# A change to a kernel

A Trainium2 kernel in raw Bass. Each change is traced through the code before it is run; then its result is given, and at the end why.

## The inputs

From the reference program:

~~~python
D_MODEL = 1024
BATCH = 1
SEQ = 256
DEPTH = 2
BRANCH_W = D_MODEL // 2
N_BRANCH = 3
SB_HDIM = 64
SB_HEADS = BRANCH_W // SB_HDIM
SB_QBLOCK = 128
MB_HDIM = 64
MB_HEADS = BRANCH_W // MB_HDIM
MB_BLOCK = 256
MB_TOPK = 3
MB_QCHUNK = 16
ROPE_THETA = 500000.0
ROPE_DIM = MB_HDIM // 4
ML_HEADS = 4
ML_HDIM = BRANCH_W // ML_HEADS
ML_CHUNK = 64
CONV_W = 4
N_GROUPS = 4
EXPERTS_PER_GROUP = 8
N_EXPERTS = N_GROUPS * EXPERTS_PER_GROUP
EXPERT_TOPK = 2
D_EXPERT = D_MODEL // 4
RMS_EPS = 1e-6
P_IN = 10 * BRANCH_W + 2 * ML_HEADS + N_BRANCH * D_MODEL
kernel_name = "hybrid_sb_moba_mlstm_hmoe"
_drawn_inputs = setup_inputs
def setup_inputs(seed: int = 0) -> dict:
    key = jax.random.key(seed)
    ks = jax.random.split(key, 20)
    def nrm(k, shape, scale):
        return jax.random.normal(k, shape, jnp.float32) * scale
    x = nrm(ks[0], (BATCH, SEQ, D_MODEL), 1.0)
    start = jax.random.randint(ks[1], (BATCH,), 0, 4096, dtype=jnp.int32)
    positions = (start[:, None] + jnp.arange(SEQ, dtype=jnp.int32)[None, :]).astype(jnp.int32)
    norm1_g = 1.0 + nrm(ks[2], (DEPTH, D_MODEL), 0.02)
    w_in = nrm(ks[3], (DEPTH, D_MODEL, P_IN), D_MODEL ** -0.5)
    qn_g = 1.0 + nrm(ks[4], (DEPTH, MB_HDIM), 0.02)
    kn_g = 1.0 + nrm(ks[5], (DEPTH, MB_HDIM), 0.02)
    conv_w = nrm(ks[6], (DEPTH, CONV_W, 2 * BRANCH_W), CONV_W ** -0.5)
    i_bias = nrm(ks[7], (DEPTH, ML_HEADS), 0.1)
    f_bias = jnp.linspace(3.0, 6.0, ML_HEADS, dtype=jnp.float32)[None, :] + nrm(ks[8], (DEPTH, ML_HEADS), 0.1)
    ml_gate_b = jnp.concatenate([i_bias, f_bias], axis=-1)
    w_branch = nrm(ks[9], (DEPTH, N_BRANCH, BRANCH_W, D_MODEL), BRANCH_W ** -0.5)
    w_out = nrm(ks[10], (DEPTH, D_MODEL, D_MODEL), D_MODEL ** -0.5)
    norm2_g = 1.0 + nrm(ks[11], (DEPTH, D_MODEL), 0.02)
    w_rg = nrm(ks[12], (DEPTH, D_MODEL, N_GROUPS), D_MODEL ** -0.5)
    b_rg = nrm(ks[13], (DEPTH, N_GROUPS), 0.01)
    w_re = nrm(ks[14], (DEPTH, D_MODEL, N_EXPERTS), D_MODEL ** -0.5)
    b_re = nrm(ks[15], (DEPTH, N_EXPERTS), 0.01)
    w1 = nrm(ks[16], (DEPTH, N_EXPERTS, D_MODEL, D_EXPERT), D_MODEL ** -0.5)
    w3 = nrm(ks[17], (DEPTH, N_EXPERTS, D_MODEL, D_EXPERT), D_MODEL ** -0.5)
    w2 = nrm(ks[18], (DEPTH, N_EXPERTS, D_EXPERT, D_MODEL), D_EXPERT ** -0.5)
    return {"x": x, "positions": positions, "norm1_g": norm1_g, "w_in": w_in,
            "qn_g": qn_g, "kn_g": kn_g, "conv_w": conv_w, "ml_gate_b": ml_gate_b,
            "w_branch": w_branch, "w_out": w_out, "norm2_g": norm2_g,
            "w_rg": w_rg, "b_rg": b_rg, "w_re": w_re, "b_re": b_re,
            "w1": w1, "w3": w3, "w2": w2}
def setup_inputs(seed=0):
    import zlib
    import numpy as np
    out = dict(_drawn_inputs(seed))
    spreads = {}
    factors = {'qn_g': 3.537, 'kn_g': 6.375, 'b_rg': 8.0, 'b_re': 6.714}
    for name, (base, spread) in spreads.items():
        noise = np.random.default_rng([zlib.crc32(name.encode()), seed]).standard_normal(out[name].shape)
        drawn = base * np.exp(spread * noise) if base else spread * noise
        out[name] = jnp.asarray(drawn.astype(out[name].dtype))
    for name, factor in factors.items():
        out[name] = (out[name] * factor).astype(out[name].dtype)
    return out
~~~

## The kernel

This version passes the check below. Parts that the changes do not touch are left out, as marked.

~~~python
from contextlib import ExitStack
import numpy as np
import concourse.bass as bass
from concourse import mybir
ALU = mybir.AluOpType
ACT = mybir.ActivationFunctionType
AX = mybir.AxisListType
F32 = mybir.dt.float32
F32R = mybir.dt.float32r
BF16 = mybir.dt.bfloat16
I32 = mybir.dt.int32
U32 = mybir.dt.uint32
P = 128
SEQ, D = 256, 1024
DEPTH = 2
NT = SEQ // P
NK = D // P
W = D // 2
# ... lines 19 to 27 left out
NG, NE, FE = 4, 32, D // 4
# ... lines 29 to 33 left out
SLOTS = 32
MAX_ROUNDS = SEQ // SLOTS
BATCH = 8
HALF = BATCH // 2
BATCHES = NE // BATCH
PAIRS = NE // 2
# ... lines 40 to 45 left out
TILES = P // SLOTS
# ... lines 47 to 50 left out
CHUNKS += [(f"g{i}", COL_GATE + i * CHUNK) for i in range(3 * D // CHUNK)]
INDEX = {name: i for i, (name, _) in enumerate(CHUNKS)}
BIG = [(n, c) for n, c in CHUNKS if n != "if"]
STREAM = [("in", c) for _, c in BIG] + [("branch", b) for b in range(3)] + [("out", n) for n in range(2)]
PLACE = {n: i for i, (n, _) in enumerate(BIG)}
# ... lines 56 to 92 left out
    def sb(self, name, shape, dt=F32):
        tile = self.nc.alloc_sbuf_tensor_at(name, shape, dt, offset=self.at)
        self.at += -(-int(np.prod(shape[1:])) * (2 if dt == BF16 else 4) // 32) * 32
        assert self.at <= self.end, (name, self.at, self.end)
        return tile
# ... lines 98 to 103 left out
def tensors(nc, ctx):
# ... lines 105 to 111 left out
    sb = whole.sb
    once_x = whole.again().sb("unit_over_x", [P, UNIT])
    t.x = sb("x_res", [P, NT, D])
# ... lines 115 to 118 left out
    t.fold, t.index, t.index_i = sb("fold", [P, SLOTS]), sb("index", [P, NE]), sb("index_i", [P, NE], I32)
    t.fold_two = sb("fold_two_matrices", [P, 2 * SLOTS])
    t.slot_no = sb("slot_no", [P, SLOTS])
# ... lines 122 to 137 left out
    sb = one.again().sb
    t.mbqk = sb("mb_qk", [P, 2, NT, W])
    t.sbk, t.sbv = sb("sb_kT", [P, NC, SEQ]), sb("sb_v", [P, NT, W])
    t.pre = sb("ml_pre_mb_qkT", [P, 2 * NC * (SEQ + 3)])
    t.mlqk = sb("ml_qk", [P, 2 * NC, SEQ])
    t.sbq = sb("sb_qT", [P, NC, SEQ])
    t.tri_strict = one.again().sb("tri_strict", [P, P])
    one_b = one.again()
    sb = one_b.sb
    units_one = sb("units_over_attention", [P, 4, UNIT])
    t.act1, t.u = sb("silu_h1", [P, 2, SLOTS]), sb("h3_weighted", [P, 2, SLOTS])
    t.lg = sb("logits", [P, NT, NR])
    t.gmax, t.gsum, t.gkmin = (sb(n, [P, NT]) for n in ("group_max", "group_sum", "group_key_min"))
    t.gexp, t.ohg, t.keyg = (sb(n, [P, NT, NG]) for n in ("group_exp", "group_pick", "group_key"))
    t.er, t.w1, t.w2 = (sb(n, [P, NT, NG]) for n in ("max_ratio", "first_w", "second_w"))
    t.oh1, t.oh2 = (sb(n, [P, NT, NE]) for n in ("first_pick", "second_pick"))
    t.tops, t.top_at = sb("top_logits", [P, NT, NG, EPG]), sb("top_places", [P, NT, NG, EPG], U32)
    t.A = sb("assigned", [P, NT, NE], BF16)
    t.most = sb("most_tokens", [P, 2])
    two = whole.part(73728)
    r = two.again()
    t.aT = [r.sb(f"xnT_{n}", [P, NK, SEQ], F32R) for n in ("high", "low")]
    branches = r.sb("branchT_parts", [P, 3, 2, NC, SEQ], F32R)
    t.brT = [branches[:, :, part] for part in range(2)]
    gates_at = r.at
    t.gates = r.sb("gates", [P, NC + 3 * NK, SEQ])
# ... lines 164 to 170 stand in the diff
    XT1 = r.sb("XT1", [P, NK, BATCH * SLOTS])
    t.wif, t.ifT = r.again().sb("w_if", [P, NK, SLOTS]), Region(nc, r.at + 1024, two.end).sb("if_by_feature", [P, SEQ])
    units_gate = r.sb("unit_over_gates", [P, UNIT])
# ... lines 174 to 180 stand in the diff
    t.xn_hi, t.xn_lo = ([first, second] for first, second in zip(xn_first, xn_second))
    units_split = split_buffers.sb("units_over_splits", [P, 6, UNIT])
    one_, split_ = ([b[:, i, :] for i in range(n)] for b, n in ((units_one, 4), (units_split, 6)))
    t.once = [once_y[:, :], once_XT1[:, :], once_selT[:, :], once_x[:, :]]
    t.ring = [one_[0], one_[2], one_[1], one_[3], units_branch[:, 0, :], units_branch[:, 1, :], t.ring_a[:, 2, :],
              units_gate[:, :], t.ring_a[:, 3, :], units_branch[:, 2, :], t.ring_a[:, 0, :], t.ring_a[:, 1, :]]
    t.ring += [split_[i] for i in (0, 3, 1, 4, 2, 5)]
    t.ring_a_at, t.split_at = [10, 11, 6, 8], 12
    three = whole.again()
    r = three.again()
    t.slot_i = r.sb("slot_no_i", [P, SLOTS], I32)
    t.trineg, t.negones = (r.sb(n, [P, P]) for n in ("trineg", "negones"))
    sb = three.again().sb
    t.ta, t.tb, t.tw = sb("attn_a", [P, 4, 384]), sb("attn_b", [P, 4, 384]), sb("attn_w", [P, 4, 384])
    r = three.again()
    t.softplus_hi, _, t.softplus_lo = (r.sb(n, [P, 4, 384], F32R) for n in ("softplus_high", "softplus_r", "softplus_low"))
    t.convw, t.convr = sb("conv_w", [P, 4 * 2 * NC]), sb("conv_rows", [4 * 2 * NC, P])
    sb = spare.sb
    t.qkg = sb("qk_gain", [P, 2, HD])
    t.mlb = sb("ml_bias", [P, 2 * ML_HEADS])
    t.hss, t.hrs = sb("head_sq", [P, 2, NT * HEADS]), sb("head_rstd", [P, 2, NT * HEADS])
    t.r4 = sb("rot_tmp", [P, 4, NT, HEADS, ROT])
    t.mxb, t.nmx, t.sums, t.rsum = (sb(n, [P, 4, 2]) for n in ("row_max", "neg_max", "row_sum", "inv_sum"))
    t.iff, t.lf, t.lft, t.Fc, t.av = (sb(n, [P, NT, ML_HEADS * k]) for n, k in
                                      (("if_pre", 2), ("log_f", 1), ("log_f_tmp", 1), ("F_cum", 1), ("a_row", 1)))
    t.flo, t.den, t.dneg = (sb(n, [P, 4, 2]) for n in ("floor", "den", "den_neg"))
    r = three.again()
    sb = r.sb
    t.xT = three.again().sb("xT_router", [P, NK, SEQ])
    t.XT = [sb("XT0", [P, NK, BATCH * SLOTS]), XT1]
    sel_at = r.at
    t.sel, t.selw = sb("select", [P, NT, HALF, 2, 2 * SLOTS], F32R), sb("select_weighted", [P, NT, BATCH, SLOTS])
    t.xg = [Region(nc, at, three.end).sb(f"x_grouped_{n}", [P, D]) for n, at in (("first", sel_at), ("second", r.at))]
    t.cw = [sb(f"slot_weight{i}", [P, BATCH * SLOTS]) for i in range(2)]
    t.h = sb("h", [P, FE])
    t.hid = [sb(f"hid{i}", [P, 2, 2, SLOTS]) for i in range(2)]
    t.ps_a = ctx.enter_context(nc.psum_tensor("ps_a", [P, 4, 512], F32))
    t.ps_b = ctx.enter_context(nc.psum_tensor("ps_b", [P, 4, 512], F32))
    t.mixer_sems, t.expert_sems, t.lasting_sems = (Sems(nc, ctx) for _ in range(3))
# ... lines 220 to 225 left out
def mixer_unit(sp, t, d, l, u, sem):
# ... lines 227 to 230 left out
    elif kind == "branch":
# ... lines 232 to 243 left out
def setup(nc, t, d):
# ... lines 245 to 250 left out
        for tt in range(NT):
# ... lines 252 to 257 left out
    def run_gpsimd(pool):
# ... lines 259 to 263 left out
        nc.gpsimd.iota(t.slot_i[:, :], pattern=[[1, SLOTS]], base=1, channel_multiplier=0).then_inc(constants, 1)
# ... lines 265 to 274 left out
    def run_tensor(pe):
        pe.wait_ge(constants, 1)
        for _ in range(16):
            nc.tensor.matmul(t.ps_a[:, 0, 0:P], t.ones[:, :], t.ones[:, :], start=True, stop=True)
        pe.wait_ge(constants, MASKED)
    def run_scalar(act):
        ch = Chain(act, ach)
        nc.scalar.preload_act_table_set(EXP_LN)
        for tt in range(NT):
# ... lines 284 to 288 left out
        ch.after(nc.scalar.activation(t.rs[:, :], t.msum[:, :], ACT.Ln, bias=t.eps[:, :], scale=1.0 / D))
        nc.scalar.activation(t.rs[:, :], t.rs[:, :], ACT.Exp, scale=-0.5).then_inc(rs_ready, 1)
        act.wait_ge(rs_ready, 1)
        for tt in range(NT):
            nc.scalar.activation(t.xs[:, tt, CHUNK:], t.x[:, tt, CHUNK:], ACT.Copy,
# ... lines 294 to 303 left out
        for tt in range(NT):
# ... lines 305 to 327 left out
        ch.after(v.scalar_tensor_tensor(out=t.ang[:, :, :], in0=t.turn[:, :, :], scalar=-c,
                                        in1=t.ang[:, :, :], op0=ALU.mult, op1=ALU.add))
    ch.after(v.tensor_scalar(t.turn[:, :, :], t.ang[:, :, :], np.pi / 2, -two_pi, ALU.is_gt, ALU.mult))
    ch.after(v.scalar_tensor_tensor(out=t.turn[:, :, :], in0=t.ang[:, :, :], scalar=np.pi / 2,
                                    in1=t.turn[:, :, :], op0=ALU.add, op1=ALU.add))
# ... lines 333 to 335 left out
def layer(nc, t, d, l):
    S = t.mixer_sems
# ... lines 338 to 340 left out
    mlpre = t.pre[:, :].rearrange("p (c n) -> p c n", n=SEQ + 3)
    mbqkT = t.pre[:, 0:2 * NC * SEQ].rearrange("p (q c n) -> p q c n", q=2, c=NC)
# ... lines 343 to 348 left out
    smalls, xn_split = S("small_loads"), S("xn_split")
    xT_done = S("xT_done")
    slot_in = [S(f"weights_in{i}") for i in range(MIX_RING)]
    hi_ready, lo_ready, part_used = S("high_ready"), S("low_ready"), S("part_used")
    begun, if_done, proj_copied, out_hi, xhi, merged_hi, merged_lo = (S(n) for n in (
        "first_high_and_zeros", "if_done", "proj_copied", "branch_high", "xn_high", "merged_high", "merged_low"))
    sb_split = S("sb_softplus_split")
    cw_t, cw_ready = S("convw_transposed"), S("convw_ready")
    conv_done, silu_done = S("conv_done"), S("silu_done")
    sb_z, sb_ln, sb_sp, sb_spm, sb_c, sb_w, sb_wm, sb_o, sb_e = (S(n) for n in (
        "sb_scores", "sb_log1p", "sb_softplus", "sb_softplus_masked", "sb_exponent", "sb_w",
        "sb_w_masked", "sb_out", "sb_out_copied"))
    mb_sq, mb_ss, mb_rs, mb_rot, mb_t, mb_tc = (S(n) for n in (
        "mb_squares", "mb_sums", "mb_rstd", "mb_rotated", "mb_transposed", "mb_T_copied"))
    mb_s, mb_m, mb_exp, mb_p, mb_pt, mb_w, mb_o, mb_e = (S(n) for n in (
        "mb_scores", "mb_max", "mb_exp", "mb_probs", "mb_probsT", "mb_probsT_copied", "mb_out", "mb_out_copied"))
    if_b, if_sp, lf_r, f_done, f_ready, abc, abc_used, d_ready, w_ready, fl_in, fl_ready = (S(n) for n in (
        "if_biased", "if_softplus", "log_f_ready", "F_done", "a_diag_ready", "a_rows", "a_rows_used", "d_ready",
        "w_ready", "floor_in", "floor_ready"))
    ml_s, ml_p, ml_pt, ml_w, ml_o, ml_e, sig = (S(n) for n in (
        "ml_scores", "ml_probs", "ml_probsT", "ml_probsT_copied", "ml_out", "ml_out_ready", "gates_ready"))
    merged, xm_added, ml_prod = S("merged"), S("x_mixed"), S("ml_product")
    ang_ready, trig_ready = S("angles_ready"), S("trig_ready")
    dch, ach = S("dve_chain"), S("act_chain")
    router_in, wr_ready = S("router_loads"), S("router_scaled")
    out_parts, if_T = S("out_parts"), S("if_T_copied")
    xg_ready = [S("x_grouped_first"), S("x_grouped_second")]
    x_tr, xT_act, xT_dve = S("x_transposed"), S("xT_by_scalar"), S("xT_by_vector")
    sq_done, msum_ready, rs_ready = S("sum_sq_done"), S("sum_sq_both"), S("rstd_ready")
    logits_done, exps_in, exps_done, picked, counted = (S(n) for n in (
        "logits_done", "exps_in", "exps_done", "picked", "counted"))
    S = t.expert_sems
    xn_hi_done, xn_lo_done, rounds_ready = S("xn_high_done"), S("xn_low_done"), S("rounds_ready")
    unit_in = [S(f"unit_in{i}") for i in range(len(t.once) + len(t.ring))]
    unit_used = S("unit_used")
    sel_ready, selw_ready = S("select_ready"), S("weighted_ready")
# ... lines 385 to 392 stand in the diff
    round_over, stored = S("round_over"), S("stored")
# ... lines 394 to 400 stand in the diff
    logits = [psA[:, tt, 0:NR] for tt in range(NT)]
    counts, most_of = psA[:, 3, :], psA[:, 2, 0:NE]
    SMALLS = 8
    ROUTER = 6
    order, used, steps = [], [], []
    banks, gathers = 0, 0
    h_used = []
    def hidden(e):
        steps.append(("hidden", (e, len(order))))
        for kind in ("w1", "w3"):
            order.append((kind, e))
            used.append((used[-1] if used else 0) + GROUPS)
    def hidden_T(e):
        nonlocal banks
        steps.append(("hT", (e, banks)))
        banks += 1
        h_used.append(banks)
    def outputs(p):
        steps.append(("y", (p, len(order))))
        order.extend((("w2", 2 * p), ("w2", 2 * p + 1)))
        used.extend(2 * [used[-1] + TILES])
    selecting = []
    def gather():
        nonlocal banks, gathers
        n, i = gathers // len(STEPS) + 1, gathers % len(STEPS)
# ... lines 426 to 434 left out
    for p in range(PAIRS):
        last = p == PAIRS - 1
# ... lines 437 to 463 left out
    outputs(PAIRS - 1)
    steps.append(("scatter", PAIRS - 1))
# ... lines 466 to 470 left out
    y_used = [used[n] for what, arg in steps if what == "y" for n in arg[1:]]
# ... lines 472 to 489 left out
    def of_hidden(w):
        return ps_x[:, 0:4 * SLOTS].rearrange("p (j w s) -> p w j s", j=2, w=2)[:, w]
# ... lines 492 to 495 left out
    def run_sync(sp):
# ... lines 497 to 500 left out
        def units_ahead(u):
# ... lines 502 to 505 left out
            elif u == 35:
                sp.wait_ge(mb_s, 2)
                load_unit(sp, ring_units[1])
            elif u == 37:
# ... lines 510 to 512 left out
            elif u == 38:
# ... lines 514 to 517 left out
            elif u == MIX_UNITS - 1:
# ... lines 519 to 574 left out
        with sp.Fori(0, rounds) as r:
            for i in range(RING, len(ring_units)):
                sp.wait_ge(unit_used, used[ring_units[i - RING]])
                load_unit(sp, ring_units[i])
            with sp.If(r + 1 < rounds):
                if not last_layer:
                    mixer_begins(sp, l + 1)
                sp.wait_ge(round_over, 3)
# ... lines 583 to 588 left out
        if not last_layer:
            mixer_begins(sp, l + 1)
            load_gain1(sp, t, d, l + 1)
            for u in range(MIX_RING):
                for at in (t.ring_a_at[u], t.split_at)[:1 if u else 2]:
                    sp.wait_ge(unit_used, max(c for n, c in enumerate(used) if place_of(n) == ONCE + at))
                mixer_unit(sp, t, d, l + 1, u, t.ahead[u])
        else:
            for tt in range(NT):
                for n in range(2):
                    c = slice(n * CHUNK, (n + 1) * CHUNK)
                    sp.wait_ge(x_out, 2 * tt + n + 1)
# ... lines 601 to 631 left out
    def run_tensor(pe):
        mm, tr = nc.tensor.matmul, nc.tensor.transpose
# ... lines 634 to 636 left out
        for b in range(4):
            if b == 2:
                pe.wait_ge(next_chain, 1 + NT)
            for k in (2 * b, 2 * b + 1):
                for tt in range(NT):
                    o = (k % 2) * SEQ + tt * P
# ... lines 643 to 658 left out
        def by_feature(i, pair, xT, q, rows):
            hi, lo = part(i)
            for k in range(2):
# ... lines 662 to 664 left out
                for s in range(4):
                    dst = pair[:, s // 2, (s % 2) * SEQ:(s % 2 + 1) * SEQ]
                    wh, wl = (w[:, k, s * P:(s + 1) * P] for w in (hi, lo))
                    xh, xl = (x[:, row, :] for x in xT)
                    mm(dst, wh, xh, start=row == 0 and s % 2 == 0, stop=False, skip_group_check=True)
                    mm(dst, wh, xl, start=False, stop=False, skip_group_check=True)
                    last = mm(dst, wl, xh, start=False, stop=row == rows - 1, skip_group_check=True)
            last.then_inc(part_used, 1)
        def project(name, parts=range(PARTS)):
            i = INDEX[name]
            pair = psP[:, 2 * (i % 2):2 * (i % 2) + 2, :]
            if i >= 2:
                pe.wait_ge(proj_copied, i - 1)
            if name == "if":
                for i in range(2):
                    for part in range(2):
                        for c in range(TILES):
                            ins = mm(pair[c * SLOTS:(c + 1) * SLOTS, 0, 0:SEQ], t.wif[:, 2 * c + i, :],
                                     aT[part][:, 2 * c + i, :].bitcast(F32), start=i == 0 and part == 0,
                                     stop=i == 1 and part == 1, skip_group_check=True)
# ... lines 685 to 692 left out
        def if_fold():
            pe.wait_ge(if_T, 1)
            pair = psP[:, 2 * (INDEX["if"] % 2):2 * (INDEX["if"] % 2) + 2, :]
            for tt in range(NT):
                ins = mm(pair[:, 1, tt * 2 * ML_HEADS:(tt + 1) * 2 * ML_HEADS], t.ifT[:, tt * P:(tt + 1) * P],
                         t.fold[:, 0:2 * ML_HEADS], start=tt == 0, stop=True, skip_group_check=True)
# ... lines 699 to 701 left out
        def sb_scores(g):
# ... lines 703 to 707 left out
            for hh in range(4):
                o, c = head(4 * g + hh)
                mm(psA[:, hh, 0:256], sbk[o:o + HD, c, 0:P], sbq[o:o + HD, c, :], start=True, stop=True)
                last = mm(psA[:, hh, 256:384], sbk[o:o + HD, c, P:], sbq[o:o + HD, c, P:], start=False, stop=True,
                          skip_group_check=True)
            last.then_inc(sb_z, 1)
        def sb_cumsum(g):
            pe.wait_ge(sb_split, 2 * (g + 1))
            for hh in range(4):
                for b in (t.softplus_hi, t.softplus_lo):
                    mm(psA[:, hh, 0:256], t.trineg_r[:, :], b[:, hh, 0:256], start=False, stop=True,
                       skip_group_check=True)
                    mm(psA[:, hh, P:256], t.negones_r[:, :], b[:, hh, 256:384], start=False, stop=True,
                       skip_group_check=True)
                    last = mm(psA[:, hh, 256:384], t.trineg_r[:, :], b[:, hh, 256:384], start=False, stop=True,
                              skip_group_check=True)
            last.then_inc(sb_c, 1)
        def weigh_values(g, v, done):
            for hh in range(4):
                h = 4 * g + hh
                o, _ = head(h)
                dst = psA[o:o + HD, hh - hh % 2, :]
                mm(dst[:, 0:256], v[:, 0, h * HD:(h + 1) * HD], tw[:, hh, 0:256], start=True, stop=True,
                   skip_group_check=True)
                last = mm(dst[:, P:256], v[:, 1, h * HD:(h + 1) * HD], tw[:, hh, 256:384], start=False, stop=True,
                          skip_group_check=True)
# ... lines 734 to 738 left out
        def mb_transposes():
            pe.wait_ge(mb_rot, 2)
            pe.wait_ge(abc_used, 1)
            for q in range(2):
                for c in range(NC):
                    for tt in range(NT):
                        o = (c % 2) * SEQ + tt * P
# ... lines 746 to 767 left out
        def ml_cumsum():
            pe.wait_ge(lf_r, 1)
            pe.wait_ge(sb_e, 2)
            mm(psA[:, 0, 0:4], t.tri[:, :], lf[:, 0, :], start=True, stop=True, skip_group_check=True)
            mm(psA[:, 0, 4:8], t.tri[:, :], lf[:, 1, :], start=False, stop=True, skip_group_check=True)
            mm(psA[:, 0, 4:8], t.ones[:, :], lf[:, 0, :], start=False, stop=True,
               skip_group_check=True).then_inc(f_done, 1)
# ... lines 775 to 787 left out
        def ml_out():
            pe.wait_ge(ml_w, 1)
            pe.wait_ge(proj_copied, INDEX["mlv"] + 1)
            for c in range(NC):
                mm(psA[:, c, 0:256], mlv[:, 0, c * P:(c + 1) * P], tw[:, c, 0:256], start=True, stop=False,
                   skip_group_check=True)
                last = mm(psA[:, c, P:256], mlv[:, 1, c * P:(c + 1) * P], tw[:, c, 256:384], start=False,
                          stop=True, skip_group_check=True)
            last.then_inc(ml_o, 1)
        npj = [len(CHUNKS)]
        def take_pair():
# ... lines 799 to 804 left out
            return psP[:, 2 * (n % 2):2 * (n % 2) + 2, :]
# ... lines 806 to 841 left out
        def out_tile(q):
            return out_part(pair[:, 0, :], 0, q, slice(0, CHUNK))
        def third_quarter(q):
            return out_part(pair[:, 1, 0:256], 1, q, slice(0, 256))
        def last_quarter(q):
            return out_part(psP[:, 3, 0:256], 1, q, slice(256, CHUNK))
# ... lines 848 to 851 left out
        def idle_work(count):
            for _ in range(count):
                mm(ps_y[:, 0:P], t.ident[:, :], t.ones[:, :], start=True, stop=True)
# ... lines 855 to 857 left out
        for b in range(2):
            for k in (2 * b, 2 * b + 1):
                for tt in range(NT):
                    o = (k % 2) * SEQ + tt * P
# ... lines 862 to 870 left out
        for tt in range(NT):
# ... lines 872 to 896 left out
        def x_to_sums(tt, n2):
            return mm(psP[:, 2 * tt + n2, :], t.ident[:, :], t.x[:, tt, n2 * CHUNK:(n2 + 1) * CHUNK], start=True,
                      stop=False, skip_group_check=True)
# ... lines 900 to 902 left out
        mm(counts[:, 0:2 * NE], t.tri_bf[:, :], t.A[:, :, :].rearrange("p t e -> p (t e)"), start=True, stop=True,
           skip_group_check=True)
        mm(counts[:, NE:2 * NE], t.ones_bf[:, :], t.A[:, 0, :], start=False, stop=True,
           skip_group_check=True).then_inc(counted, 1)
        for tt in range(NT):
# ... lines 908 to 910 left out
        def rows(bank, q):
            for i in range(2):
                k = 2 * q + i
                for tt in range(NT):
                    for part in (t.xn_hi, t.xn_lo):
                        last = mm(bank[:, i * 256:(i + 1) * 256], part[tt][:, k * P:(k + 1) * P],
                                  t.sel[:, tt, :, 0, :], start=tt == 0 and part is t.xn_hi,
                                  stop=tt == NT - 1 and part is t.xn_lo)
# ... lines 919 to 924 left out
        def select_T(bank, q):
            for j in range(2):
                for tt in range(NT):
                    o = j * SEQ + tt * P
# ... lines 929 to 931 left out
        def first_rows():
            for tt in range(NT):
                pe.wait_ge(sel_ready, tt + 1)
                pe.wait_ge(xn_hi_done, tt + 1)
                for k in range(NK):
                    if tt == 0 and k == NK // 2:
                        pe.wait_ge(counts_read, 1)
                    features = slice(k * P, (k + 1) * P)
                    mm(first_bank(k), t.xn_hi[tt][:, features], t.sel[:, tt, :, 0, :], start=tt == 0 and k % 2 == 0,
                       stop=False, skip_group_check=True)
                    if k == 0:
                        pe.wait_ge(xn_lo_done, tt + 1)
                    last = mm(first_bank(k), t.xn_lo[tt][:, features], t.sel[:, tt, :, 0, :], start=False,
                              stop=tt == NT - 1, skip_group_check=True)
                    if tt == NT - 1 and k % 2:
                        last.then_inc(rows_given, 1)
        def hidden(e, n):
            if e:
                pe.wait_ge(h_copied, e)
            else:
                pe.wait_ge(rows_act, 3)
                pe.wait_ge(rows_dve, 1)
            slots = slice(e % BATCH * SLOTS, (e % BATCH + 1) * SLOTS)
            xT = t.XT[e // BATCH % 2]
            units = [unit_buf(n + w).rearrange("p (k n) -> p k n", k=NK) for w in range(2)]
            arrived(pe, n)
            if e == NE - 1:
                idle_work(5)
            arrived(pe, n + 1)
            rows_each = NK // GROUPS
            for i in range(rows_each):
                for w in range(2):
                    for g in range(GROUPS):
                        c, k = GROUPS * w + g, rows_each * g + i
                        ins = mm(ps_h[c * SLOTS:(c + 1) * SLOTS, :], xT[:, k, slots], units[w][:, k, :],
                                 start=i == 0, stop=i == rows_each - 1, skip_group_check=True)
                        if i == rows_each - 1:
                            ins.then_inc(unit_used, 1)
        def outputs(p, n):
            if p == PAIRS - 2:
                idle_work(11)
            arrived(pe, n)
# ... lines 974 to 980 stand in the diff
                for n2 in range(2):
                    for e in range(2):
                        c = 2 * n2 + e
                        w2 = unit_buf(n + e)[:, j * D + n2 * 512:j * D + (n2 + 1) * 512]
                        ins = mm(ps_y[c * SLOTS:(c + 1) * SLOTS, :], t.hid[p % 2][:, e, j, :], w2, start=j == 0,
                                 stop=j == 1, skip_group_check=True)
                        if j == 1:
                            ins.then_inc(unit_used, 1)
        first_rows()
        pe.wait_ge(rounds_ready, 1)
        rounds = pe.value_load(t.rounds[0:1, 0:1], min_val=1, max_val=MAX_ROUNDS)
        with pe.Fori(0, rounds) as r:
            for what, arg in steps:
                if what == "hidden":
                    hidden(*arg)
                elif what == "y":
                    outputs(*arg)
                elif what == "first":
                    bank = first_step_bank(arg)
                    if arg == 0:
                        pe.wait_ge(selw_ready, NT)
                    else:
                        pe.wait_ge(sel_ready, 2 * NT)
                        pe.wait_ge(first_taken, 1)
                    (select_T(bank, arg - 1) if arg else slot_weights(bank)).then_inc(first_given, 1)
                elif what == "gather":
                    n, i, uses = arg
                    kind, k = STEPS[i]
                    if uses:
                        pe.wait_ge(taken, uses)
                    if kind == "rows":
                        pe.wait_ge(sel_ready, 2 * NT * n + NT)
                        last = rows(ps_x, k)
                    elif kind == "weights":
                        pe.wait_ge(selw_ready, NT * (n + 1))
                        last = slot_weights(ps_x)
                    else:
                        pe.wait_ge(sel_ready, 2 * NT * (n + 1))
                        last = select_T(ps_x, k)
# ... lines 1020 to 1038 stand in the diff
                    e, uses = arg
                    pe.wait_ge(h_copied, e + 1)
                    if uses:
                        pe.wait_ge(taken, uses)
                    for j in range(2):
                        o = 2 * j * SLOTS
                        last = mm(ps_x[:, o:o + 2 * SLOTS], t.h[:, j:FE:2], t.fold_two[:, :], start=True, stop=True)
                    last.then_inc(given, 1)
            with pe.If(r + 1 < rounds):
                pe.wait_ge(s_last, 4)
                pe.sem_inc(round_over, 1)
                pe.wait_ge(go_pe, 1)
                pe.sem_clear(go_pe)
                first_rows()
        if not last_layer:
            idle_work(20)
    def run_scalar(act):
        ch = Chain(act, ach)
        A = nc.scalar.activation
        splits = [1]
        def split(count):
            for _ in range(count):
                i = splits[0]
                splits[0] += 1
                if i >= MIX_PARTS:
                    return
# ... lines 1065 to 1071 left out
                A(mix_buf(whi, i), mix_raw(i), ACT.Copy).then_inc(hi_ready, 1)
        def x_high(b):
            act.wait_ge(t.gain_in, 16 * (l + 1))
            act.wait_ge(xT_done, b + 1)
            for k in (2 * b, 2 * b + 1):
                A(aT[0][:, k, :], psA[:, b, (k % 2) * SEQ:(k % 2 + 1) * SEQ], ACT.Copy,
# ... lines 1078 to 1081 left out
        def out_high(b, g, ready):
            act.wait_ge(ready, g + 1)
            A(brT[0][:, b, 2 * g:2 * g + 2, :], psA[:, 0:3:2, 0:256], ACT.Copy).then_inc(out_hi, 1)
        dest = {"sbq": (sbq, 1.0 / 8), "sbk": (sbk, 1.0), "sbv": (sbv, 1.0), "mbv": (mbv, 1.0), "mlv": (mlv, 1.0)}
        def copy(name):
# ... lines 1087 to 1091 left out
            src = psP[:, 2 * (i % 2):2 * (i % 2) + 2, :]
# ... lines 1093 to 1095 left out
            elif name in dest:
# ... lines 1097 to 1099 left out
            elif name in ("mbq", "mbk"):
                dst = mbqk[:, int(name == "mbk"), :, :]
            elif name in ("mlq", "mlk"):
                o = NC * int(name == "mlk")
                dst = mlpre[:, o:o + NC, 3:]
                src = src.rearrange("p b (c n) -> p (b c) n", n=SEQ)
            else:
                o = 0 if name == "mlo" else NC + 4 * int(name[1:])
                dst = gates[:, o:o + 4, :]
                src = src.rearrange("p b (c n) -> p (b c) n", n=SEQ)
            A(dst, src, ACT.Copy, scale=scale).then_inc(proj_copied, 1)
# ... lines 1111 to 1115 left out
        def sb_high(g):
            act.wait_ge(sb_spm, 2 * (g + 1))
            A(t.softplus_hi[:, :, :], tb[:, :, :], ACT.Copy).then_inc(sb_split, 1)
# ... lines 1119 to 1130 left out
        def mb_copyT():
            act.wait_ge(mb_t, 1)
            for q, s in ((0, 1.0 / 8), (1, 1.0)):
                A(mbqkT[:, q, :, :], psA[:, 2 * q:2 * q + 2, :].rearrange("p b (c n) -> p (b c) n", n=SEQ),
                  ACT.Copy, scale=s).then_inc(mb_tc, 1)
# ... lines 1136 to 1141 left out
        def copy_w(src_done, count, done):
            act.wait_ge(src_done, count)
            A(tw[:, :, :], psA[:, :, 0:384], ACT.Copy).then_inc(done, 1)
# ... lines 1145 to 1154 left out
        A(convw[:, :], psA[:, 0, 0:32], ACT.Copy).then_inc(cw_ready, 1)
        act.wait_ge(if_done, TILES)
        A(t.ifT[:, :], psP[:, 2 * (INDEX["if"] % 2), 0:SEQ], ACT.Copy).then_inc(if_T, 1)
# ... lines 1158 to 1188 left out
        A(brT[0][:, 2], tb[:, :, 0:256], ACT.Copy).then_inc(out_hi, 1)
        split(2); sigmoid(NC + 2 * NK, NC + 3 * NK, "g5")
        nc.scalar.preload_act_table_set(EXP_LN)
        for half in range(2):
            split(2)
            act.wait_ge(merged, 5 + half)
            A(aT[0][:, 4 * half:4 * half + 4, :], gates[:, NC + 4 * half:NC + 4 * half + 4, :],
              ACT.Copy).then_inc(merged_hi, 1)
        split(8)
        def rstd(tt, summed, done):
            act.wait_ge(summed, tt + 1)
            r = t.rs[:, tt:tt + 1]
            ch.after(A(r, t.msum[:, tt:tt + 1], ACT.Ln, bias=t.eps[:, :], scale=1.0 / D))
# ... lines 1202 to 1207 left out
        halves = [slice(n * CHUNK, (n + 1) * CHUNK) for n in range(2)]
# ... lines 1209 to 1212 left out
        for tt in range(NT):
            square(tt, t.x[:, tt, halves[0]], CHUNK, 0, sq_done, tt)
        for b in range(2):
            act.wait_ge(x_tr, b + 1)
            A(t.xT[:, 2 * b:2 * b + 2, :], psA[:, b, :].rearrange("p (k n) -> p k n", k=2),
              ACT.Copy).then_inc(xT_act, 1)
        A(grouped(t.xg[1][:, :])[:, :, 0:P // 2], t.x[:, 1, 0:CHUNK].rearrange("p (q k) -> p k q", k=NK),
          ACT.Copy).then_inc(xg_ready[1], 1)
        def x_normalised(tt, parts):
            act.wait_ge(rs_ready, tt + 1)
            act.wait_ge(xg_ready[tt], parts)
            A(t.xn_hi[tt][:, :], t.xg[tt][:, :], ACT.Copy, scale=t.rs[:, tt:tt + 1]).then_inc(xn_hi_done, 1)
# ... lines 1225 to 1232 left out
        A(t.xT[:, 4:6, P:], psA[:, 3, 0:256].rearrange("p (k n) -> p k n", k=2), ACT.Copy).then_inc(xT_act, 1)
# ... lines 1234 to 1243 left out
        def first_rows():
            for k in range(6):
                act.wait_ge(rows_given, k // 2 + 1)
                ins = A(t.XT[0][:, k, :], first_bank(k), ACT.Copy, scale=t.g2K[:, k:k + 1])
# ... lines 1248 to 1252 left out
        with act.Fori(0, rounds) as r:
            for what, arg in steps:
                if what == "hidden":
                    e, n = arg
                    act.wait_ge(unit_used, used[n + 1])
                    if e:
                        act.wait_ge(given, h_used[e - 1])
                    A(t.h[:, :], ps_h, ACT.Copy).then_inc(h_copied, 1)
                elif what == "first":
                    act.wait_ge(first_given, arg + 1)
                    if arg == 0:
                        A(t.cw[0][:, :], first_step_bank(0)[:, 0:256], ACT.Copy).then_inc(first_taken, 1)
                elif what == "first_selT":
                    for q in range(2):
                        A(t.selT[0][:, 2 * q:2 * q + 2, :], first_step_bank(1 + q).rearrange("p (q n) -> p q n", n=SEQ),
                          ACT.Copy).then_inc(first_taken, 1)
                elif what == "gather":
                    n, i, uses = arg
                    kind, k = STEPS[i]
                    buf = n % 2
                    act.wait_ge(given, uses + 1)
                    if kind == "rows":
                        for i in range(2):
                            row = 2 * k + i
                            ins = A(t.XT[buf][:, row, :], ps_x[:, i * 256:(i + 1) * 256], ACT.Copy,
                                    scale=t.g2K[:, row:row + 1])
                    elif kind == "weights":
                        ins = A(t.cw[buf][:, :], ps_x[:, 0:256], ACT.Copy)
                    else:
                        ins = A(t.selT[buf][:, 2 * k:2 * k + 2, :], ps_x.rearrange("p (q n) -> p q n", n=SEQ),
                                ACT.Copy)
                    ins.then_inc(taken, 1)
                elif what == "hT":
                    e, uses = arg
                    act.wait_ge(given, uses + 1)
                    if e:
                        act.wait_ge(hid_ready, e)
                    A(t.act1[:, :, :], of_hidden(0), ACT.Silu).then_inc(silu_h, 1)
                elif what == "y":
                    p, n = arg
# ... lines 1293 to 1299 stand in the diff
                act.wait_ge(go_act, 1)
                act.sem_clear(go_act)
                first_rows()
        if not last_layer:
            nc.scalar.preload_act_table_set(EXP_LN)
            for tt in range(NT):
                for n in range(2):
                    act.wait_ge(x_out, 2 * tt + n + 1)
                    if n + tt < 2:
                        square(tt, t.x[:, tt, halves[n]], CHUNK, n, esq_done, 2 * tt + n)
            act.wait_ge(esum_ready, NT)
            Chain(act, next_chain).after(A(t.rs[:, :], t.msum[:, :], ACT.Ln, bias=t.eps[:, :], scale=1.0 / D))
            A(t.rs[:, :], t.rs[:, :], ACT.Exp, scale=-0.5).then_inc(next_rs, 1)
            act.wait_ge(next_rs, 1)
            mixer_begins(act, l + 1)
            for tt in range(NT):
                A(xs[:, tt, CHUNK:], t.x[:, tt, CHUNK:], ACT.Copy, scale=t.rs[:, tt:tt + 1]).then_inc(next_chain, 1)
    def run_vector(dve):
        ch = Chain(dve, dch)
        v = nc.vector
        splits = [0]
        def split(count):
            for _ in range(count):
                i = splits[0]
                splits[0] += 1
# ... lines 1325 to 1327 left out
                v.tensor_tensor(mix_buf(wlo, i), mix_raw(i), mix_buf(whi, i).bitcast(F32),
                                ALU.subtract).then_inc(lo_ready, 1)
        def x_low(b):
            for k in (2 * b, 2 * b + 1):
                dve.wait_ge(xhi, 2 * b + 2)
                v.scalar_tensor_tensor(out=aT[1][:, k, :], in0=psA[:, b, (k % 2) * SEQ:(k % 2 + 1) * SEQ],
                                       scalar=t.gain1[:, k:k + 1], in1=aT[0][:, k, :].bitcast(F32),
                                       op0=ALU.mult, op1=ALU.subtract).then_inc(xn_split, 1)
# ... lines 1336 to 1345 left out
        def sb_low(g):
            dve.wait_ge(sb_split, 2 * g + 1)
            v.tensor_tensor(t.softplus_lo[:, :, :], tb[:, :, :], t.softplus_hi[:, :, :].bitcast(F32),
                            ALU.subtract).then_inc(sb_split, 1)
        def out_low(b, g, done):
            dve.wait_ge(out_hi, 2 * b + g + 1)
            o = slice(2 * g, 2 * g + 2)
            v.tensor_tensor(brT[1][:, b, o, :], psA[:, 0:3:2, 0:256], brT[0][:, b, o, :].bitcast(F32),
                            ALU.subtract).then_inc(done, 1)
        def conv(q):
# ... lines 1356 to 1358 left out
            for j in range(4):
                for c in range(q * NC, q * NC + NC):
                    w = convw[:, 8 * j + c:8 * j + c + 1]
                    src = mlpre[:, c, j:j + SEQ]
# ... lines 1363 to 1370 left out
        def mb_norm(q):
# ... lines 1372 to 1381 left out
            v.tensor_tensor(x1, r4[:, 0], r4[:, 1], ALU.subtract)
# ... lines 1383 to 1412 left out
        def log_f():
            dve.wait_ge(if_sp, 1)
            v.scalar_tensor_tensor(out=lf[:, :, :], in0=iff[:, :, 4:8], scalar=0.0, in1=lft[:, :, :],
                                   op0=ALU.min, op1=ALU.subtract).then_inc(lf_r, 1)
        def a_diag():
            dve.wait_ge(f_done, 1)
            ch.after(v.tensor_copy(Fc[:, :, :], psA[:, 0, 0:8].rearrange("p (t h) -> p t h", t=NT)))
            ch.after(v.tensor_tensor(av[:, :, :], iff[:, :, 0:4], Fc[:, :, :], ALU.subtract))
# ... lines 1421 to 1463 left out
        def merge(b, half):
# ... lines 1465 to 1468 left out
            ps = psP[:, 2 * (i % 2):2 * (i % 2) + 2, :].rearrange("p b (c n) -> p (b c) n", n=SEQ)
# ... lines 1470 to 1480 left out
        ch.after(v.scalar_tensor_tensor(out=ta[:, :, :], in0=psA[:, :, 0:384], scalar=float(ML_HD) ** -0.5,
                                        in1=ta[:, :, :], op0=ALU.mult, op1=ALU.mult))
# ... lines 1483 to 1495 left out
        v.tensor_tensor(brT[1][:, 2], tb[:, :, 0:256], brT[0][:, 2].bitcast(F32), ALU.subtract).then_inc(ml_e, 1)
        split(2); merge(1, 1)
        for half in range(2):
            split(1); merge(2, half); split(1)
            dve.wait_ge(merged_hi, half + 1)
            o = slice(4 * half, 4 * half + 4)
            v.tensor_tensor(aT[1][:, o, :], gates[:, NC + 4 * half:NC + 4 * half + 4, :],
                            aT[0][:, o, :].bitcast(F32), ALU.subtract).then_inc(merged_lo, 1)
        split(8)
        out = [psP[:, 2 * (i % 2):2 * (i % 2) + 2, :] for i in (len(CHUNKS) + 6, len(CHUNKS) + 7)]
# ... lines 1506 to 1516 left out
        def low(tt):
            dve.wait_ge(xn_hi_done, tt + 1)
            v.scalar_tensor_tensor(out=t.xn_lo[tt][:, :], in0=t.xg[tt][:, :], scalar=t.rs[:, tt:tt + 1],
                                   in1=t.xn_hi[tt][:, :].bitcast(F32), op0=ALU.mult,
                                   op1=ALU.subtract).then_inc(xn_lo_done, 1)
# ... lines 1522 to 1536 left out
        third, last = slice(CHUNK, CHUNK + 256), slice(CHUNK + 256, D)
        group_x(0, slice(0, CHUNK), 1)
        experts_begin(dve)
        dve.wait_ge(out_parts, 1)
        add_out(0, out[1][:, 0, :], slice(CHUNK, D))
        group_x(0, slice(CHUNK, D), 2)
# ... lines 1543 to 1552 left out
        add_out(1, psP[:, 3, 0:256], last)
# ... lines 1554 to 1562 left out
        oh1, oh2, A = (b[:, :, :].rearrange(four, g=NG) for b in (t.oh1, t.oh2, t.A))
# ... lines 1564 to 1583 left out
        v.tensor_tensor(t.gexp[:, :, :], groups, bc(t.gmax[:, :], 2, NG), ALU.subtract).then_inc(exps_in, 1)
        v.tensor_tensor(t.er[:, :, :], t.tops[:, :, :, 1], t.tops[:, :, :, 0], ALU.subtract).then_inc(exps_in, 1)
        dve.wait_ge(picked, 1)
        dve.wait_ge(counted, 1)
        ch.after(v.scalar_tensor_tensor(out=t.place[:, :, :], in0=counts[:, 0:2 * NE].rearrange(
            "p (t e) -> p t e", t=NT), scalar=1.0, in1=t.A[:, :, :], op0=ALU.add, op1=ALU.mult))
        def select(n, again):
            ex = slice(n * BATCH, (n + 1) * BATCH)
            for tt in range(NT):
                v.tensor_tensor(t.sel[:, tt, :, again, :].rearrange("p q (e s) -> p q e s", e=2),
                                bc(bc(t.slot_no[:, :], 1, 2), 1, HALF),
                                bc(t.place[:, tt, ex].rearrange("p (q e) -> p q e", e=2), 3, SLOTS),
                                ALU.is_equal).then_inc(sel_ready, 1)
        def weigh(n, chain):
            ex = slice(n * BATCH, (n + 1) * BATCH)
            dve.wait_ge(sel_ready, 2 * NT * (n + 1))
            for tt in range(NT):
                v.tensor_tensor(t.selw[:, tt].rearrange("p (q e) s -> p q e s", e=2),
                                t.sel[:, tt, :, 0, :].bitcast(F32).rearrange("p q (e s) -> p q e s", e=2),
                                bc(t.comb[:, tt, ex].rearrange("p (q e) -> p q e", e=2), 3, SLOTS),
                                ALU.mult).then_inc(selw_ready, 1)
            chain.after(v.tensor_scalar(t.place[:, :, ex], t.place[:, :, ex], -float(SLOTS), None, ALU.add))
# ... lines 1606 to 1617 left out
        ch.after(v.tensor_scalar(t.most[:, 1:2], t.most[:, 0:1], SLOTS / 2 - 0.5, 1.0 / SLOTS, ALU.add, ALU.mult))
# ... lines 1619 to 1632 left out
        select(0, 1)
        weigh(0, Chain(dve, again_chain))
        rounds = dve.value_load(t.rounds[0:1, 0:1], min_val=1, max_val=MAX_ROUNDS)
        rch = Chain(dve, round_chain)
        with dve.Fori(0, rounds) as r:
            for what, arg in steps:
                if what == "selection":
                    n, piece, uses = arg
                    if piece == 0:
                        dve.wait_ge(*((given, uses) if uses else (first_given, 3)))
                    if piece < 2:
                        select(n, piece)
                    else:
                        weigh(n, rch)
                elif what == "hT":
                    e, uses = arg
                    p = e // 2
                    dve.wait_ge(silu_h, e + 1)
                    if e == 0:
                        dve.wait_ge(first_taken, 1)
                    cw = t.cw[e // BATCH % 2][:, e % BATCH * SLOTS:(e % BATCH + 1) * SLOTS]
                    v.tensor_tensor(t.u[:, :, :], of_hidden(1), bc(cw, 1, 2), ALU.mult).then_inc(taken, 1)
                    dve.wait_ge(taken, uses + 1)
                    if p >= 2:
                        dve.wait_ge(unit_used, y_used[p - 2])
                    v.tensor_tensor(t.hid[p % 2][:, e % 2], t.u[:, :, :], t.act1[:, :, :],
# ... lines 1659 to 1667 stand in the diff
                dve.wait_ge(go_dve, 1)
                dve.sem_clear(go_dve)
                select(0, 0)
                select(0, 1)
                first_rows()
                weigh(0, Chain(dve, again_chain))
        def sums_to_x(tt, n):
            dve.wait_ge(s_last, 2 * tt + n + 1)
            v.tensor_copy(t.x[:, tt, n * CHUNK:(n + 1) * CHUNK], psP[:, 2 * tt + n, :]).then_inc(x_out, 1)
        for tt in range(NT):
            for n in range(2):
                sums_to_x(tt, n)
        if not last_layer:
            last = Chain(dve, again_chain)
            last.n = 1
            dve.wait_ge(x_out, 4)
            last.after(v.scalar_tensor_tensor(
                out=t.squares[:, :], in0=t.x[:, 1, CHUNK:], scalar=1.0, in1=t.x[:, 1, CHUNK:], op0=ALU.mult,
                op1=ALU.mult, accum_out=t.sq[:, 1, 1:2]))
            sum_squares(0, esq_done, 3, esum_ready)
            sum_squares(1, esq_done, 3, esum_ready)
            mixer_begins(dve, l + 1)
            dve.wait_ge(next_rs, 1)
            for tt in range(NT):
                v.tensor_scalar(xs[:, tt, 0:CHUNK], t.x[:, tt, 0:CHUNK], t.rs[:, tt:tt + 1], None,
                                ALU.mult).then_inc(xs_ready, 1)
    return run_sync, run_gpsimd, run_tensor, run_scalar, run_vector
def build_program(nc, d):
    with ExitStack() as ctx:
        t = tensors(nc, ctx)
        stages = [setup(nc, t, d)] + [layer(nc, t, d, l) for l in range(DEPTH)]
        with nc.Block(no_gpsimd_drain=True) as block:
            @block.sync
            def _(sp):
                for run_sync, _, _, _, _ in stages:
                    run_sync(sp)
            @block.gpsimd
            def _(pool):
                for _, run_gpsimd, _, _, _ in stages:
                    run_gpsimd(pool)
            @block.tensor
            def _(pe):
                for _, _, run_tensor, _, _ in stages:
                    run_tensor(pe)
            @block.scalar
            def _(act):
                for _, _, _, run_scalar, _ in stages:
                    run_scalar(act)
            @block.vector
            def _(dve):
                for _, _, _, _, run_vector in stages:
# ... lines 1719 to 1725 left out
def kernel(**inputs):
# ... lines 1727 to 1740 left out
    d.out = nc.dram_tensor("out_0_dram", (1, SEQ, D), _mybir.dt.float32, kind="ExternalOutput").ap()
# ... lines 1742 to 1744 left out
~~~

## The check

Each version is built for the chip and then run in the instruction-level simulator with its race detector on. The run must end, and the outputs must be finite and agree with the reference within bounds. A version can fail by a data race, a semaphore race, a deadlock, NaN or inf, wrong values, a read of memory that it has not written, or a refusal by the build. The simulator fills memory that was never written with NaN and refuses most reads of bytes that still belong to an earlier tile. The race detector takes semaphore waits and drains, with what follows from them, as order. Queue order serves between TensorE's matmuls and transposes, except in the row-tile case below; on another engine it does not order a compute instruction's write after an earlier compute instruction's read, whatever the distance. It also counts as data races, when nothing orders them, two engines on one PSUM bank and 32-partition quadrant, reads included; two matmuls from different row tiles of one tiling mode into one bank and quadrant; and two Pool instructions in which different Q7 cores both read or both write the same 16 partitions, the cores being counted from each operand's start partition. A wait on an engine's compute instruction covers its earlier compute instructions. Most reads of SBUF or PSUM bytes last written under another tensor's name are refused, padding included.

## Change 1, to the kernel above

~~~diff
--- before.py
+++ after.py
@@ -164,7 +164,7 @@
     r = two.again()
     xn_second = [r.sb(f"xn_second_{n}", [P, D], F32R) for n in ("hi", "lo")]
     once_selT = r.again().sb("unit_over_selectT", [P, UNIT])
-    t.selT = [r.sb(f"selectT{i}", [P, HALF, SEQ], F32R) for i in range(2)]
+    t.selT = [r.sb(f"selectT{i}", [P, HALF, SEQ]) for i in range(2)]
     units_branch = r.sb("units_over_branches", [P, 3, UNIT])
     xn_first = [r.sb("xn_first_hi", [P, D], F32R)]
     once_XT1 = r.again().sb("unit_over_XT1", [P, UNIT])
@@ -174,7 +174,7 @@
     t.xs = r.again().sb("scaled_x", [P, NT, D])
     once_y = r.again().sb("unit_over_y", [P, UNIT])
     y_at = r.part(2 * 4 * D)
-    t.yhi, t.ylo = (y_at.sb(n, [P, D // 2], F32R) for n in ("y_hi", "y_lo"))
+    t.y = y_at.sb("y", [P, D // 2])
     t.squares = y_at.sb("last_squares", [P, D // 2])
     spare = r.again()
     xn_first.append(r.sb("xn_first_lo", [P, D], F32R))
@@ -385,8 +385,8 @@
     rows_given, rows_act, rows_dve = S("first_rows_given"), S("first_rows_act"), S("first_rows_dve")
     first_given, first_taken, given, taken = S("first_given"), S("first_taken"), S("bank_given"), S("bank_taken")
     h_copied, silu_h, hid_ready = S("h_copied"), S("silu_h_done"), S("hid_ready")
-    yhi_done, ylo_done, s_done, s_last, x_out = (S(n) for n in (
-        "y_high_done", "y_low_done", "scattered", "last_scattered", "x_out"))
+    y_by_act, y_by_dve, s_done, s_last, x_out = (S(n) for n in (
+        "y_by_scalar", "y_by_vector", "scattered", "last_scattered", "x_out"))
     x_in_sums, counts_read = S("x_in_sums"), S("counts_read")
     esq_done, esum_ready, next_rs = S("next_sum_sq"), S("next_sum_sq_both"), S("next_rstd")
     xs_ready, next_chain = S("next_x_scaled"), S("next_act_chain")
@@ -394,7 +394,7 @@
     round_chain, again_chain = S("round_dve_chain"), S("again_dve_chain")
     go_pe, go_act, go_dve = S("go_on_pe"), S("go_on_act"), S("go_on_dve")
     of_a_round = [unit_used, sel_ready, selw_ready, rows_given, rows_act, rows_dve, first_given, first_taken,
-                  given, taken, h_copied, silu_h, hid_ready, yhi_done, ylo_done, s_done, s_last, round_over,
+                  given, taken, h_copied, silu_h, hid_ready, y_by_act, y_by_dve, s_done, s_last, round_over,
                   round_chain, again_chain, *unit_in]
     psP, psA = t.ps_a, t.ps_b
     ps_h, ps_x, ps_y = t.ps_b[:, 0, 0:FE], t.ps_b[:, 1, :], t.ps_b[:, 2, :]
@@ -974,7 +974,8 @@
             arrived(pe, n + 1)
             pe.wait_ge(hid_ready, 2 * p + 2)
             if p:
-                pe.wait_ge(ylo_done, p)
+                pe.wait_ge(y_by_act, p)
+                pe.wait_ge(y_by_dve, p)
             else:
                 pe.wait_ge(first_taken, 3)
             for j in range(2):
@@ -1020,19 +1021,16 @@
                     last.then_inc(given, 1)
                 elif what == "scatter":
                     p = arg
-                    pe.wait_ge(yhi_done, p + 1)
+                    pe.wait_ge(y_by_act, p + 1)
+                    pe.wait_ge(y_by_dve, p + 1)
                     for tt in range(NT):
-                        for y in (t.yhi, t.ylo):
-                            if y is t.ylo and tt == 0:
-                                pe.wait_ge(ylo_done, p + 1)
-                            for n2 in range(2):
-                                rows_of = slice(n2 * 2 * SLOTS, (n2 + 1) * 2 * SLOTS)
-                                last = mm(psP[:, 2 * tt + n2, :],
-                                          t.selT[p // HALF % 2][rows_of, p % HALF, tt * P:(tt + 1) * P],
-                                          y[rows_of, :], start=False, stop=p == PAIRS - 1 and y is t.ylo,
-                                          skip_group_check=True)
-                                if p == PAIRS - 1 and y is t.ylo:
-                                    last.then_inc(s_last, 1)
+                        for n2 in range(2):
+                            rows_of = slice(n2 * 2 * SLOTS, (n2 + 1) * 2 * SLOTS)
+                            last = mm(psP[:, 2 * tt + n2, :],
+                                      t.selT[p // HALF % 2][rows_of, p % HALF, tt * P:(tt + 1) * P],
+                                      t.y[rows_of, :], start=False, stop=p == PAIRS - 1, skip_group_check=True)
+                            if p == PAIRS - 1:
+                                last.then_inc(s_last, 1)
                     if p < PAIRS - 1:
                         last.then_inc(s_done, 1)
                 elif what == "hT":
@@ -1293,7 +1291,7 @@
                     act.wait_ge(unit_used, used[n])
                     if p:
                         act.wait_ge(s_done, p)
-                    A(t.yhi[:, :], ps_y, ACT.Copy).then_inc(yhi_done, 1)
+                    A(t.y[:, 0:256], ps_y[:, 0:256], ACT.Copy).then_inc(y_by_act, 1)
             with act.If(r + 1 < rounds):
                 act.wait_ge(s_last, 4)
                 act.sem_inc(round_over, 1)
@@ -1659,9 +1657,11 @@
                                     ALU.mult).then_inc(hid_ready, 1)
                     dve.wait_ge(hid_ready, e + 1)
                 elif what == "y":
-                    p, _ = arg
-                    dve.wait_ge(yhi_done, p + 1)
-                    v.tensor_tensor(t.ylo[:, :], ps_y, t.yhi[:, :].bitcast(F32), ALU.subtract).then_inc(ylo_done, 1)
+                    p, n = arg
+                    dve.wait_ge(unit_used, used[n])
+                    if p:
+                        dve.wait_ge(s_done, p)
+                    v.tensor_copy(t.y[:, 256:512], ps_y[:, 256:512]).then_inc(y_by_dve, 1)
             rch.until(rch.n)
             with dve.If(r + 1 < rounds):
                 dve.sem_inc(round_over, 1)
~~~

### Trace

1. The diff, hunk by hunk.
- Hunk 1: `t.selT` goes from F32R to F32, same shape `[P, HALF, SEQ]`, same bytes.
- Hunk 2: `t.yhi`, `t.ylo` become one F32 `t.y` `[P, 512]`; `last_squares` moves 2048 bytes lower in `y_at`.
- Hunks 3, 4: `yhi_done`, `ylo_done` are renamed `y_by_act`, `y_by_dve`, also in `of_a_round`.
- Hunk 5: `outputs(p)` waits on both new semaphores at `p` before writing `ps_y`.
- Hunk 6: the scatter waits on both at `p + 1` and issues 4 fp32 matmuls in place of 8 into `psP[:, 2 * tt + n2, :]`.
- Hunk 7: ScalarE copies `ps_y[:, 0:256]` to `t.y[:, 0:256]`.
- Hunk 8: VectorE waits on `unit_used`, `s_done`, then copies `ps_y[:, 256:512]` to `t.y[:, 256:512]`; `dve.wait_ge(yhi_done, p + 1)` is gone.

2. Space and names. `sb` counts 4 bytes for F32 and F32R alike, so `selT` keeps its place. `y_at = r.part(2 * 4 * D)` is 8192 bytes; `y` and `last_squares` take 2048 + 2048 = 4096. `last_squares` now lies on bytes 2048..4095, where `y_lo` was; the printed access is the output of the `scalar_tensor_tensor` after `dve.wait_ge(x_out, 4)`, a write. `t.y` is written whole, columns 0:256 by ScalarE and 256:512 by VectorE, before the scatter's two waits let it be read. `once_y` aliases these bytes; the wait that frees it for VectorE's write is taken up in step 5.

3. Operands of the scatter. Stationary `selT[...][rows_of, p % HALF, tt * P:(tt + 1) * P]` is 64 partitions by 128 columns, moving `t.y[rows_of, :]` is 64 by 512, both F32, both starting at partition 0 for `n2 = 0` and 64 for `n2 = 1`. The output is 512 fp32 columns, one bank. The two row tiles write banks `2 * tt` and `2 * tt + 1`, so no bank takes two row tiles. The writers of `selT`, `A(t.selT[buf][...], ps_x.rearrange(...), ACT.Copy)` and, in `first_selT`, `A(t.selT[0][...], first_step_bank(1 + q).rearrange(...), ACT.Copy)`, now write F32 from fp32 PSUM, a 4-byte copy. `start=False` continues the group that `x_to_sums` opens with `start=True`. One fp32 product replaces the sum of high and low products, so the value added is the same quantity.

4. Counts on the tensor queue. `s_last` rose once per matmul with `p == PAIRS - 1 and y is t.ylo`: 2 tiles × 2 halves = 4. It now rises once per matmul at `p = 15`: again 4, matching `wait_ge(s_last, 4)` and `wait_ge(s_last, 2 * tt + n + 1)`, in the order banks 0, 1, 2, 3. `s_done` rises once for `p = 0..14`. `y_by_act` and `y_by_dve` each have a single incrementing engine and rise once per pair.
- `p = 0`: `outputs` waits `first_taken >= 3`; scatter waits both `>= 1`.
- `p = 7`: `outputs` waits both `>= 7`, the copies of pair 6, before overwriting `ps_y`; scatter waits both `>= 8`.
- `p = 15`: `outputs` waits 15, scatter waits 16.
Both readers of `ps_y` are thus finished before TensorE writes it again. `idle_work(11)` at `p == PAIRS - 2` writes `ps_y[:, 0:P]` ahead of those waits, so it depends on the scatter of pair 13 standing earlier in `steps`; that scatter waits on both copies at 14, as it waited on both before. The lines that order `steps` (437 to 463) are left out.

5. VectorE's new waits. Does `used[n]` mark the end of the writes to `ps_y`? `outputs(p)` does `used.extend(2 * [used[-1] + TILES])` with `TILES = 128 // 32 = 4`, and the four `j == 1` matmuls each increment `unit_used`. So `used[n]` is reached on the last matmul of the pair. Is the write of `t.y[:, 256:512]` ordered after the previous scatter's read? `dve.wait_ge(s_done, p)` waits on the last matmul of scatter `p - 1`. For `p = 0` the `unit_used` wait covers all earlier TensorE instructions, including reads of weights under `once_y` and the last scatter of a previous round. Can the waits close a cycle? Before the change VectorE waited at this step on `yhi_done`, which itself followed these same two conditions; the new waits ask for less, so they cannot block where the old one passed.

6. The two readers of `ps_y`. `ps_y = t.ps_b[:, 2, :]` is one bank, 512 fp32 columns, 128 partitions, written in all four quadrants by `c = 0..3`. ScalarE reads columns 0:256, bytes 0..1023 of the bank; VectorE reads columns 256:512, bytes 1024..2047 of the same bank; both on all four quadrants. Is one ordered after the other?
- ScalarE at `p = 0`: `act.wait_ge(unit_used, used[n])`, then `A(t.y[:, 0:256], ps_y[:, 0:256], ACT.Copy)`.
- VectorE at `p = 0`: `dve.wait_ge(unit_used, used[n])`, then `v.tensor_copy(t.y[:, 256:512], ps_y[:, 256:512])`.
Both are released by one increment of TensorE. The removed `dve.wait_ge(yhi_done, p + 1)` was the line that held VectorE's read until ScalarE's had ended; no `dve.wait_ge(y_by_act, ...)` or `act.wait_ge(y_by_dve, ...)` takes its place.

7. Does an indirect chain order them? Each engine walks `steps` in the same order, so a wait ahead of VectorE's copy sits in an earlier step. VectorE's waits on ScalarE there are `silu_h` and `first_taken`, incremented by ScalarE instructions of earlier steps, issued before its copy of pair `p`. `unit_used >= used[n]` comes from matmuls that waited only on `y_by_act >= p`, the previous pair's copy, and `s_done >= p` from a scatter that waited on the same value. The reverse direction is symmetric: ScalarE's waits reach `y_by_dve >= p` at most. For `p = 0`, 7 and 15 alike, nothing places either copy of pair `p` after the other. The Trainium skill, "PSUM — Partial Sum Buffer", states that two different engines on one bank and quadrant collide, a ScalarE read with a VectorE read included, and even at disjoint columns; it tells the author to guard by bank and quadrant, not by address. The check counts exactly this pair as a data race.

8. Remaining places. The SBUF halves `t.y[:, 0:256]` and `t.y[:, 256:512]` are disjoint bytes, so the two writes do not meet. The round-end clears take the renamed semaphores through `of_a_round`; VectorE increments `round_over` after its loop, as one of the three that `sp.wait_ge(round_over, 3)` counts. VectorE now waits on `s_done`, whose values it meets one increment at a time from TensorE alone. The clearing lines 583 to 588 are left out.

9. Weighing. Space, operands, counts and the TensorE-side waits close in steps 2 to 5, so the build should go through. The unordered reads of bank 2 of `ps_b` by ScalarE and VectorE lack a semaphore chain on every schedule, and `rounds` is at least 1, so the pair is met in layer 0, first round, step `("y", p = 0)`. The forecast is a data race by PSUM bank conflict on `ps_y`, reported before any output is compared.

Verdict before the run: it fails with a data race (chance of passing: 3 in 100).

### Result

The version failed with a data race.

~~~text
PsumBankConflict: PSUM bank conflict (core 0): Activation READ(ps_b) and the earlier DVE READ(ps_b) both use PSUM bank 6, partitions 0-31, and nothing orders them: the earlier instruction is DVE instruction #316 and engine Activation is only synchronized with DVE instructions through #313.
Prior Instruction I-10445 : DVE TensorCopy wait:S[unit_used]>=16 out=[dt.float32@y_133_set+256:[[512, 128], [1, 256]]] in=[dt.float32@ps_b_set+1280:[[2048, 128], [1, 256]]]  update:S[y_by_vector]++1
Current Instruction I-8744 : ACT Activation wait:S[unit_used]>=16 out=[dt.float32@y_133_set:[[512, 128], [1, 256]]] in=[dt.float32@ps_b_set+1024:[[2048, 128], [1, 256]], 0, 1, 0] func=ActivationFunctionType.Copy  update:S[y_by_scalar]++1
~~~

## Trying a fix

Steps 6 and 7 found this: bank 6 is `ps_y`, both copies wait only on `unit_used` 16, and Activation knows DVE through #313, not #316. The repair must separate them by quadrant: partitions 0-63 for ScalarE, 64-127 for VectorE, so both copies stay independent.

~~~diff
--- before.py
+++ after.py
@@ -1292,5 +1292,5 @@
                     if p:
                         act.wait_ge(s_done, p)
-                    A(t.y[:, 0:256], ps_y[:, 0:256], ACT.Copy).then_inc(y_by_act, 1)
+                    A(t.y[0:64, :], ps_y[0:64, :], ACT.Copy).then_inc(y_by_act, 1)
             with act.If(r + 1 < rounds):
                 act.wait_ge(s_last, 4)
@@ -1662,5 +1662,5 @@
                     if p:
                         dve.wait_ge(s_done, p)
-                    v.tensor_copy(t.y[:, 256:512], ps_y[:, 256:512]).then_inc(y_by_dve, 1)
+                    v.tensor_copy(t.y[64:128, :], ps_y[64:128, :]).then_inc(y_by_dve, 1)
             rch.until(rch.n)
             with dve.If(r + 1 < rounds):
~~~

ScalarE reads quadrants 0 and 1 of bank 6, VectorE quadrants 2 and 3, so no bank and quadrant is shared. Together they still fill `t.y`, and TensorE waits for both before each scatter and each rewrite of `ps_y`. Counts and space stay as they were. What remains is a fault hidden behind the first: the left-out order of `steps` around `idle_work`, or a left-out wait that leaned on the removed `yhi_done` wait. Chance of passing: 88 in 100.

The patched version passed the check.

The run confirms that the quadrant split clears the conflict and that space, names and counts hold with both semaphores; the patched version was not run on a chip. The patch cures the fault, adds no wait and gives up only the split by columns. The quadrant split was not the only possible repair, as the try's "must" suggests: a `dve.wait_ge(y_by_act, p + 1)` before VectorE's copy would also order the reads, but the two copies would then no longer be independent. The run tested both edited lines together.

## Why change 1 failed

The rule is that two engines on one PSUM bank and 32-partition quadrant must be ordered, reads included, whatever the columns. The check states it, and so does the Trainium skill, "PSUM — Partial Sum Buffer". In the original kernel both engines also read `ps_y`, and `dve.wait_ge(yhi_done, p + 1)` held VectorE back.

A chip would be harmed when the reads overlap: that page reports a collision error, status 1004, and mostly wrong data for colliding readers.

The trace in hindsight. Steps 6 and 7 decided it, and their conclusion holds. Neither instruction in the message shows an `s_done` wait, which fits `p = 0`. Step 7's list of VectorE's waits on ScalarE is incomplete: `dve.wait_ge(taken, uses + 1)` also counts ScalarE's `taken` increments from its gather copies; those belong to earlier steps, so the conclusion stands. Its clause that the matmuls behind `unit_used` waited only on `y_by_act >= p` is false as written: they also wait on `hid_ready`, on `y_by_dve >= p` and on their weights, and at `p = 0` on `first_taken` in place of the two copy semaphores. Those waits, too, reach neither copy of pair `p`.

Step 4 on `idle_work(11)` and step 8 on the round-end clears rested on left-out lines. Step 4 also missed `idle_work(5)` in `hidden` at `e == NE - 1`, which writes `ps_y[:, 0:P]` without a wait on the two copies of its own and so leans on the left-out order of `steps` in the same way. The patched version keeps both idle calls, both copy semaphores and their places in `of_a_round`, and it passed, so the two-semaphore form is now run past the first pair. How many rounds the run took is not shown. The patched version also keeps the F32 `selT`, `t.y` and the four-matmul scatter, which settles steps 2 and 3 for the build and simulator. The trace named no second fault, and the run showed none.

To carry over. When the copy out of a PSUM result is split between ScalarE and VectorE, check whether both parts lie in one bank and quadrant, and whether a wait still orders one read after the other. A split by columns within one bank leaves them there; a split by partitions at a quadrant boundary does not. A removed wait between two readers of a bank matters even where no data passes between them.
